# A change to a kernel

A Trainium2 kernel in raw Bass. Each change is traced through the code before it is run; then its result is given, and at the end why.

## The inputs

From the reference program:

~~~python
D_MODEL = 1024
BATCH = 1
SEQ = 256
DEPTH = 2
DEC_BATCH = 8
DEC_SEQ = 8
PAST_LEN = 2048
PAGE_SIZE = 128
CHUNK = 128
D_A = D_MODEL // 2
CH_A = 128
G_A = D_A // CH_A
D_B = D_MODEL // 2
EXPAND_B = 128
H_B = D_B // EXPAND_B
DK_B = EXPAND_B
DV_B = D_B // H_B
HGRN_CHUNK = 64
SPLITS = [D_A, D_A, D_B, D_B, D_B, D_B, D_MODEL, D_MODEL]
IN_COLS = sum(SPLITS)
D_FF = ((8 * D_MODEL // 3 + 127) // 128) * 128
N_EXPERTS = 8
TOP_K = 2
N_DENSE = (DEPTH + 1) // 2
N_MOE = DEPTH // 2
EPS = 1e-6
kernel_name = "gmlp_hgrn2_gated_hybrid_step"
_drawn_inputs = setup_inputs
def setup_inputs(seed: int = 0) -> dict:
    key = jax.random.key(seed)
    ks = jax.random.split(key, 24)
    f32 = jnp.float32
    def nrm(k, shape, scale):
        return jax.random.normal(k, shape, f32) * scale
    def gain(k, shape):
        return 1.0 + 0.05 * jax.random.normal(k, shape, f32)
    return {
        "x_prompt": nrm(ks[0], (BATCH, SEQ, D_MODEL), 1.0),
        "x_sample": nrm(ks[1], (DEC_BATCH, DEC_SEQ, D_MODEL), 1.0),
        "state_hgrn": nrm(ks[2], (DEPTH, DEC_BATCH, H_B, DK_B, DV_B), 0.5),
        "norm_mix_g": gain(ks[3], (DEPTH, D_MODEL)),
        "w_in": nrm(ks[4], (DEPTH, D_MODEL, IN_COLS), D_MODEL ** -0.5),
        "ln_v_g": gain(ks[5], (DEPTH, D_A)),
        "ln_v_b": nrm(ks[6], (DEPTH, D_A), 0.02),
        "w_spatial": nrm(ks[7], (DEPTH, G_A, CHUNK, CHUNK), CHUNK ** -0.5),
        "b_spatial": gain(ks[8], (DEPTH, G_A, CHUNK)),
        "lower_bounds": nrm(ks[9], (DEPTH, D_B), 0.5),
        "hgrn_norm_g": gain(ks[10], (DEPTH, D_B)),
        "w_branch_a": nrm(ks[11], (DEPTH, D_A, D_MODEL), D_A ** -0.5),
        "w_branch_b": nrm(ks[12], (DEPTH, D_B, D_MODEL), D_B ** -0.5),
        "w_out": nrm(ks[13], (DEPTH, D_MODEL, D_MODEL), D_MODEL ** -0.5),
        "norm_ffn_g": gain(ks[14], (DEPTH, D_MODEL)),
        "dense_w_gate": nrm(ks[15], (N_DENSE, D_MODEL, D_FF), D_MODEL ** -0.5),
        "dense_w_up": nrm(ks[16], (N_DENSE, D_MODEL, D_FF), D_MODEL ** -0.5),
        "dense_w_down": nrm(ks[17], (N_DENSE, D_FF, D_MODEL), D_FF ** -0.5),
        "router_w": nrm(ks[18], (N_MOE, D_MODEL, N_EXPERTS), D_MODEL ** -0.5),
        "moe_w_gate": nrm(ks[19], (N_MOE, N_EXPERTS, D_MODEL, D_FF), D_MODEL ** -0.5),
        "moe_w_up": nrm(ks[20], (N_MOE, N_EXPERTS, D_MODEL, D_FF), D_MODEL ** -0.5),
        "moe_w_down": nrm(ks[21], (N_MOE, N_EXPERTS, D_FF, D_MODEL), D_FF ** -0.5),
        "final_norm_g": gain(ks[22], (D_MODEL,)),
    }
def setup_inputs(seed=0):
    import zlib
    import numpy as np
    out = dict(_drawn_inputs(seed))
    spreads = {}
    factors = {}
    for name, (base, spread) in spreads.items():
        noise = np.random.default_rng([zlib.crc32(name.encode()), seed]).standard_normal(out[name].shape)
        drawn = base * np.exp(spread * noise) if base else spread * noise
        out[name] = __import__('jax').numpy.asarray(drawn.astype(out[name].dtype))
    for name, factor in factors.items():
        out[name] = (out[name] * factor).astype(out[name].dtype)
    return out
~~~

## The kernel

This version passes the check below. Parts that the changes do not touch are left out, as marked.

~~~python
import concourse.bass as bass
from concourse import mybir
from contextlib import ExitStack
def hybrid_trunk_program(nc, A, OUT):
    F = mybir.dt.float32
    R = mybir.dt.float32r
    I32 = mybir.dt.int32
    U32 = mybir.dt.uint32
    ALU = mybir.AluOpType
    ACT = mybir.ActivationFunctionType
    D = A["x_prompt"].shape[2]
    TP = A["x_prompt"].shape[1]
    NSEQ, LS = A["x_sample"].shape[0], A["x_sample"].shape[1]
    T = TP + NSEQ * LS
    LAYERS = A["w_in"].shape[0]
    KD = D // 128
    DA = A["ln_v_g"].shape[1]
    H = DA // 128
    FF = A["dense_w_gate"].shape[2]
    KF = FF // 128
    NE = A["router_w"].shape[2]
    TOK = [(0, 128), (128, 128), (256, 64)]
    NT = len(TOK)
# ... lines 24 to 27 left out
    LEVELS = [32, 16, 8, 4, 2, 1]
# ... lines 29 to 31 left out
    AHEAD = 3
# ... lines 33 to 69 left out
    for L in range(LAYERS):
        for sec, i in MIX:
# ... lines 72 to 132 left out
    upper = place("upper_ones", [128, 128])
# ... lines 134 to 136 left out
    bmask = place("sequence_mask", [64, NSEQ])
    r8 = place("row_spread", [LS, NSEQ * LS])
    eps_t = place("eps", [128, 1])
    NROW = 2 * LAYERS * KD + 2 * LAYERS * H
    prow = place("param_rows", [NROW, 128])
    prm = place("param_columns", [128, NROW])
    lbt = place("lower_bound_terms", [128, 5, H])
    wsp = place("spatial_raw", [128, H, 128])
    wst = place("spatial_transposed", [128, H, 128])
    wsd = place("spatial_sample", [64, H, 64])
# ... lines 147 to 150 left out
    sq = place("squares", [128, 2, T])
# ... lines 152 to 155 left out
    bst = place("ln_stats", [128, NT, 6])
    bag = place("ln_mean_var", [128, NT, 2])
# ... lines 158 to 167 left out
    rw = place("router", [128, KD, NE])
# ... lines 169 to 179 left out
    vn = later("v_normed", [128, NT, DA], F, o)
# ... lines 181 to 184 left out
    Z = later("level_product", [128, H, T], F, o); o += W5
    e_at = o
    E = later("level_decay", [128, H, T], F, o); o += W5
    Q = later("query", [128, H, T], F, o); o += W5
    k_at = o
    K = later("key", [128, H, T], F, o); o += W5
    g_at = o
    G = later("log_decay", [128, H, T], F, o); o += W5
    kdt = later("key_decayed_tok", [128, NT, DA], F, o)
    o += 4 * NT * DA
    QE = later("query_decayed", [128, H, T], F, o); o += W5
# ... lines 196 to 201 left out
    bhi = later("b_high", [128, H, T], R, k_at)
    blo = later("b_low", [128, H, T], R, g_at)
# ... lines 204 to 239 left out
    bank = [ctx.enter_context(nc.psum_tensor(f"bank{i}", [128, 512], F)) for i in range(8)]
# ... lines 241 to 246 left out
    act_emptied = sem("act_emptied")
# ... lines 248 to 252 left out
    consts_ready = sem("other_constants_ready")
# ... lines 254 to 256 left out
    router_in = sem("router_in")
# ... lines 258 to 261 left out
    lb_ready = sem("lower_bound_ready")
# ... lines 263 to 273 left out
    wst_psum = sem("spatial_transposed_psum")
    wst_ready = sem("spatial_transposed_ready")
    wsd_psum = sem("spatial_sample_psum")
    wsd_ready = sem("spatial_sample_ready")
    softplus_a = sem("softplus_forget_ready")
    logsig_ready = sem("key_argument_ready")
    bound_arg = sem("bound_argument_ready")
    softplus_b = sem("softplus_bound_ready")
    key_ready = sem("key_ready")
    cum_ready = sem("log_decay_ready")
    expg_ready = sem("decay_ready")
    qdec_ready = sem("query_decayed_ready")
    gap_ready = sem("gap_ready")
    gap_exp = sem("gap_decay_ready")
# ... lines 288 to 290 left out
    var_ready = sem("ln_var_ready")
    dev_ready = sem("ln_deviation_ready")
    vn_scaled = sem("v_scaled_ready")
# ... lines 294 to 308 left out
    pstate_out = sem("prompt_state_out")
    s0_in = [sem(f"sample_state_in_{hd}") for hd in range(H)]
    s0_out = [sem(f"sample_state_out_{hd}") for hd in range(H)]
# ... lines 312 to 314 left out
    s0_ready = sem("sample_state_ready")
    osq_ready = sem("out_squares_ready")
    ostat_psum = sem("out_mean_square_psum")
    oroot_ready = sem("out_root_ready")
    orinv_ready = sem("out_inverse_rms_ready")
    ospread_psum = sem("out_inverse_rms_spread")
    b_ready = sem("b_ready")
    b_high = sem("b_high_ready")
    b_low = sem("b_low_ready")
# ... lines 324 to 390 left out
    GATES_AT, KEYS_AT, SUMS_AT, DECAYS_AT, DIAGONAL_AT, TURN_AT, SCORES_AT, LN_AT, MIX_AT = 2, 3, 4, 5, 6, 7, 7, 8, 10
    STATES_AT, OUT_AT, SAMPLE_AT, ONORM_AT, B_AT = 14, 15, 16, 20, 21
# ... lines 393 to 401 left out
    P_MIX, P_FFN, P_LB, P_HG = 0, LAYERS * KD, 2 * LAYERS * KD, 2 * LAYERS * KD + LAYERS * H
    block = ctx.enter_context(nc.Block())
    @block.sync
    def _(sp):
        sp.dma_start(xt[:, 0:PAIRS, :], A["x_prompt"][0].rearrange("(t p) d -> p t d", p=128)).then_inc(x_in[0], 16)
        sp.dma_start(xt[0:64, PAIRS, :], A["x_sample"].rearrange("b j d -> (b j) d")).then_inc(x_in[1], 16)
        for n, (name, k) in enumerate((("norm_mix_g", KD), ("norm_ffn_g", KD), ("lower_bounds", H), ("hgrn_norm_g", H))):
            r = (P_MIX, P_FFN, P_LB, P_HG)[n]
            sp.dma_start(prow[r:r + LAYERS * k, :], A[name].rearrange("l (k p) -> (l k) p", p=128)).then_inc(rows_in, 16)
# ... lines 411 to 418 left out
        def load_expert(item, e):
            for i, (kind, j, part, k0, kt, c0, cols) in enumerate(ECH):
                for half in range(2):
                    p = 2 * i + half
                    sp.wait_ge(low_done, 2 * NEC * item + (2 * NDENSE + p - RING + 1))
                    sp.dma_start(raw[:, p % RING, 0:kt // 2 * cols].rearrange("p (k n) -> p k n", n=cols),
                                 rows(A["moe_w_" + kind][0, e], k0 + half * (kt // 2), kt // 2, c0, cols)).then_inc(
# ... lines 426 to 437 left out
    def _(pool):
        links = [0]
        def link(ins):
            links[0] += 1
            ins.then_inc(pool_link, 1)
            pool.wait_ge(pool_link, links[0])
        def layer_params(L):
            pool.dma_start(wsp[:], A["w_spatial"][L].rearrange("g t s -> t g s")).then_inc(layer_in, 16)
            pool.dma_start(bsp[:], A["b_spatial"][L].partition_broadcast(128)).then_inc(layer_in, 16)
            pool.dma_start(lng[:], A["ln_v_g"][L].partition_broadcast(128)).then_inc(layer_in, 16)
            pool.dma_start(lnb[:], A["ln_v_b"][L].partition_broadcast(128)).then_inc(layer_in, 16)
        nc.gpsimd.memset(eps_t[:], EPS).then_inc(first_ready, 1)
        nc.gpsimd.memset(ones[:], 1.0).then_inc(first_ready, 1)
        link(nc.gpsimd.memset(ident[:], 0.0))
# ... lines 452 to 459 stand in the diff
                            allow_small_or_imprecise_dtypes=True))
        link(nc.gpsimd.memset(lmask[:], 0))
        link(nc.gpsimd.affine_select(out=lmask[:, 0, :], in_=lmask[:, 0, :], compare_op=ALU.not_equal, fill=1.0, base=0,
                                     pattern=[[-1, 128]], channel_multiplier=1))
        for n, lv in enumerate(LEVELS):
            v = lmask[:, n + 1, :].rearrange("p (b c) -> p b c", c=2 * lv)
            nb = 128 // (2 * lv)
# ... lines 467 to 473 left out
        link(nc.gpsimd.memset(smask[:, TP:T:LS], 0.0))
        link(nc.gpsimd.memset(bmask[:], 1.0))
        link(nc.gpsimd.affine_select(out=bmask[:], in_=bmask[:], compare_op=ALU.is_ge, fill=0.0, base=0,
                                     pattern=[[-LS, NSEQ]], channel_multiplier=1))
        link(nc.gpsimd.affine_select(out=bmask[:], in_=bmask[:], compare_op=ALU.is_ge, fill=0.0, base=LS - 1,
                                     pattern=[[LS, NSEQ]], channel_multiplier=-1))
        nc.gpsimd.tensor_copy(r8[:].rearrange("p (b t) -> p b t", t=LS),
                              ident[0:LS, 0:LS].unsqueeze(1).broadcast_to([LS, NSEQ, LS])).then_inc(consts_ready, 1)
        def load_s0(L, hd):
            pool.dma_start(s0[hd][:], A["state_hgrn"][L, :, hd].rearrange("b p v -> p b v")).then_inc(s0_in[hd], 16)
# ... lines 484 to 489 stand in the diff
            for j, (_, sz) in enumerate(TOK):
                pool.wait_ge(vn_scaled, NT * L + j + 1)
                link(nc.gpsimd.tensor_tensor(vn[0:sz, j, :], vn[0:sz, j, :], lng[0:sz], ALU.mult))
                nc.gpsimd.tensor_tensor(vn[0:sz, j, :], vn[0:sz, j, :], lnb[0:sz], ALU.add).then_inc(vn_ready, 1)
            pool.wait_ge(vn_ready, NT * (L + 1))
            pool.dma_start(OUT["v_rows"][L].rearrange("b j c -> (b j) c"), vn[0:64, PAIRS, :]).then_inc(vrow_out, 16)
            pool.wait_ge(lev_diff, NLEV * (L + 1))
# ... lines 497 to 499 left out
            pool.wait_ge(act_emptied, tile[(L, "value", NT - 1)][3])
# ... lines 501 to 505 left out
            pool.dma_start(OUT["prompt_state"][L, 0].rearrange("h p v -> p h v"), S34[:, 1]).then_inc(pstate_out, 16)
# ... lines 507 to 509 left out
            for hd in range(H):
# ... lines 511 to 513 left out
                pool.wait_ge(s0_ready, H * L + hd + 1)
# ... lines 515 to 522 left out
        pool.wait_ge(pstate_out, 16 * LAYERS)
        pool.dma_start(gfin[:], A["final_norm_g"].partition_broadcast(128)).then_inc(gfin_in, 16)
    @block.scalar
    def _(act):
        links = [0]
        fn = nc.scalar.activation
        def link(ins):
            links[0] += 1
            ins.then_inc(act_link, 1)
            act.wait_ge(act_link, links[0])
        def split_high(c, half):
# ... lines 534 to 538 left out
            fn(whi[:, p % RING, 0:n], raw[:, p % RING, 0:n], ACT.Copy).then_inc(high_done, 1)
        def square(n, j):
            if n == 0:
                act.wait_ge(h_ready, j + 1)
            else:
                L, sec = (n - 1) // 2, ("w_out", "down")[(n - 1) % 2]
                act.wait_ge(dve_emptied, tile[(L, sec, j)][3])
            if 8 * n + j >= 2:
                act.wait_ge(summed, KD * n + j - 1)
            fn(sq[:, j % 2, :], h[:, j, :], ACT.Square).then_inc(squared, 1)
        def norm(n, parts=True):
# ... lines 550 to 552 left out
            fn(rcol[:, 0:PAIRS], bank[4][:, 0:PAIRS], ACT.Sqrt, bias=eps_t[:], scale=1.0 / D)
            fn(rcol[0:64, PAIRS:NT], bank[4][0:64, PAIRS:NT], ACT.Sqrt, bias=eps_t[0:64], scale=1.0 / D).then_inc(
                root_ready, 1)
            if parts:
                for j in range(KD):
                    act.wait_ge(xn_ready, KD * n + j + 1)
                    fn(xh[:, j, :], xn[:, j, :], ACT.Copy).then_inc(xh_ready, 1)
        def empties(L, sec, j, out, f, psz=128, cols=T, scale=1.0):
# ... lines 561 to 571 stand in the diff
            split_high(c, 1)
        act.wait_ge(lb_ready, 1)
        link(fn(lbt[:, 3], lbt[:, 0], ACT.Abs))
        link(fn(lbt[:, 3], lbt[:, 3], ACT.Exp, scale=-1.0))
        fn(lbt[:, 4], lbt[:, 3], ACT.Ln, bias=1.0).then_inc(lb_exp, 1)
        for L in range(LAYERS):
            if L:
                norm(2 * L)
# ... lines 580 to 585 stand in the diff
                elif sec == "q":
                    for j in (2 * part, 2 * part + 1):
                        empties(L, sec, j, Q[:, j, :], ACT.Silu)
                elif sec == "value" and part == 1:
                    for j, (_, sz) in enumerate(TOK):
                        empties(L, sec, j, V[0:sz, j, :], ACT.Copy, sz, DA)
                elif sec == "v" and part == 1:
                    if L:
                        act.wait_ge(vrow_out, 16 * L)
                        act.wait_ge(s0_out[1], 16 * L)
                    for j, (_, sz) in enumerate(TOK):
                        empties(L, sec, j, vn[0:sz, j, :], ACT.Gelu, sz, DA)
# ... lines 598 to 600 left out
                elif sec == "gate_a":
                    for j in (2 * part, 2 * part + 1):
                        empties(L, sec, j, xn[:, j, :], ACT.Tanh, scale=0.5)
                elif sec == "out_gate":
                    if part == 0:
                        act.wait_ge(a_ready, H * (L + 1))
                    for j in (2 * part, 2 * part + 1):
                        empties(L, sec, j, u[:, j, :], ACT.Silu)
# ... lines 609 to 647 stand in the diff
                        fn(kdt[0:sz, j, :], bank[4 + j][0:sz, :], ACT.Copy).then_inc(kdt_ready, 1)
                if SCORES_AT <= i + 1 < SCORES_AT + NLEV:
                    li = i + 1 - SCORES_AT
# ... lines 651 to 660 stand in the diff
                    fn(ahi[:, g], u[:, g], ACT.Copy).then_inc(a_high, 1)
                if i == OUT_AT:
# ... lines 663 to 684 stand in the diff
                        fn(xh[:, j, :], xn[:, j, :], ACT.Copy, scale=0.5).then_inc(merged_high, 1)
            if L % 2 == 0:
                norm(2 * L + 1)
                act.wait_ge(pstate_out, 16 * (L + 1))
                act.wait_ge(vrow_out, 16 * (L + 1))
                for q in s0_out:
                    act.wait_ge(q, 16 * (L + 1))
                for i, (sec, part) in enumerate(FFN):
                    c = first_chunk[(L, "gate")] + i
                    split_high(c + AHEAD, 0)
# ... lines 695 to 703 left out
                    if sec == "up":
                        for j in (0, 1):
                            act.wait_ge(dve_emptied, tile[(L, "up", 2 * part + j)][3])
                            fn(fh[:, 2 * part + j, :], hf[:, j, :], ACT.Copy).then_inc(hid_high, 1)
        norm(2 * LAYERS - 1, parts=False)
        act.wait_ge(pstate_out, 16 * LAYERS)
# ... lines 710 to 712 left out
        for n, (t, hf_) in enumerate(OUTS):
            act.wait_ge(sum_psum, n + 1)
            fn(acc[0:TOK[t][1], t, 512 * hf_:512 * hf_ + 512], bank[ROW_BANK[n]][0:TOK[t][1], :], ACT.Copy).then_inc(
                sum_done, 1)
        for n, (t, hf_) in enumerate(OUTS):
            act.wait_ge(hn_psum, n + 1)
            fn(hn[0:TOK[t][1], t, 512 * hf_:512 * hf_ + 512], bank[ROW_BANK[n]][0:TOK[t][1], :], ACT.Copy).then_inc(
                y_ready, 1)
        act.wait_ge(top_ready, 1)
        fn(g1[:, 0], g1[:, 0], ACT.Exp).then_inc(gap_top, 1)
        def expert_in_high(item):
            for hh in range(2):
                act.wait_ge(xg_psum, 2 * item + hh + 1)
                fn(xeh[:, 4 * hh:4 * hh + 4, :], bank[6 + hh][:], ACT.Copy).then_inc(xg_high, 1)
        def hidden_high(item, j):
            ts = group_tiles(j)
            act.wait_ge(het_psum, NG * item + j + 1)
            fn(heh[:, ts[0]:ts[-1] + 1, :], bank[4 + j % 2][:, 0:128 * len(ts)], ACT.Copy).then_inc(heh_ready, 1)
        def high_of(item, i, half):
# ... lines 732 to 735 left out
            fn(whi[:, p % RING, 0:n], raw[:, p % RING, 0:n], ACT.Copy).then_inc(high_done, 1)
        def chunk(item, i, last, ahead):
# ... lines 738 to 750 left out
            if kind == "up" and closed:
                if j == 1:
                    act.wait_ge(pickt_psum, item + 1)
                    act.wait_ge(sum_psum, NO * item + NO)
                    fn(pickt[:], bank[5][:, 0:T], ACT.Copy).then_inc(pickt_ready, 1)
# ... lines 756 to 761 left out
            if i == NEC - 1:
                act.wait_ge(pe_mark, 2 * NEC * item + (MB + 2 * NEC))
                act.wait_ge(sum_psum, NO * item + NO)
                for hh in range(2):
                    fn(Yh[:, 512 * hh:512 * hh + 512], bank[2 + hh][:], ACT.Copy).then_inc(y_ready, 1)
# ... lines 767 to 782 left out
        for t, (_, sz) in enumerate(TOK):
            act.wait_ge(fsq_ready, t + 1)
            fn(rf[0:sz, t:t + 1], ssf[0:sz, t:t + 1], ACT.Sqrt, bias=eps_t[0:sz], scale=1.0 / D).then_inc(froot_ready, 1)
    @block.vector
    def _(dve):
        links = [0]
        v = nc.vector
        def link(ins):
            links[0] += 1
            ins.then_inc(dve_link, 1)
            dve.wait_ge(dve_link, links[0])
        def split_low(c, half):
            n = piece_width(c)
            p = 2 * c + half
            dve.wait_ge(high_done, p + 1)
            v.tensor_tensor(wlo[:, p % RING, 0:n], raw[:, p % RING, 0:n],
                            whi[:, p % RING, 0:n].bitcast(F), ALU.subtract).then_inc(low_done, 1)
        def add_square(n, j):
            dve.wait_ge(squared, KD * n + j + 1)
            if j == 0:
                if n:
                    dve.wait_ge(stat_psum, n)
                v.tensor_copy(ssum[:], sq[:, 0, :]).then_inc(summed, 1)
            else:
                dve.wait_ge(summed, KD * n + j)
                v.tensor_tensor(ssum[:], ssum[:], sq[:, j % 2, :], ALU.add).then_inc(summed, 1)
        def norm(n, parts=True):
# ... lines 810 to 812 left out
            v.reciprocal(rcol[0:64, PAIRS:NT], rcol[0:64, PAIRS:NT]).then_inc(rinv_ready, 1)
            dve.wait_ge(spread_psum, n + 1)
            for j in range(KD + 1):
                if j < KD:
                    v.scalar_tensor_tensor(out=xn[:, j, :], in0=h[:, j, :], scalar=prm[:, col + j:col + j + 1],
                                           in1=bank[4][:, 0:T], op0=ALU.mult, op1=ALU.mult).then_inc(xn_ready, 1)
                if j and parts:
                    dve.wait_ge(xh_ready, KD * n + j)
                    v.tensor_tensor(xl[:, j - 1, :], xn[:, j - 1, :], xh[:, j - 1, :].bitcast(F),
                                    ALU.subtract).then_inc(xl_ready, 1)
        def waits_tile(L, sec, j):
            b, mark, _, _, _ = tile[(L, sec, j)]
# ... lines 825 to 830 left out
        v.tensor_copy(prm[:], bank[7][:, 0:NROW]).then_inc(prm_ready, 1)
# ... lines 832 to 836 left out
        add_square(0, KD - 1)
        split_low(0, 0)
        split_low(0, 1)
        dve.wait_ge(prm_ready, 1)
        v.tensor_tensor(lbt[:, 0], prm[:, P_LB + H:P_LB + 2 * H], prm[:, P_LB:P_LB + H], ALU.subtract).then_inc(lb_ready, 1)
        norm(0)
        for c in range(1, AHEAD):
            split_low(c, 0)
            split_low(c, 1)
        dve.wait_ge(lb_exp, 1)
        dve.wait_ge(lb_ready, 1)
        link(v.scalar_tensor_tensor(out=lbt[:, 1], in0=lbt[:, 0], scalar=0.0, in1=lbt[:, 4], op0=ALU.min,
                                    op1=ALU.subtract))
        v.tensor_tensor(lbt[:, 2], lbt[:, 1], lbt[:, 0], ALU.subtract).then_inc(lb_ready, 1)
# ... lines 851 to 856 stand in the diff
                                       op0=ALU.mult, op1=ALU.subtract).then_inc(merged_low, 1)
            for i, (sec, part) in enumerate(MIX):
                c = base(L) + i
                split_low(c + AHEAD, 0)
                if sec == "branch_a":
                    for j in range(4 * part, 4 * part + 4):
                        b = waits_tile(L, sec, j)
                        dve.wait_ge(act_emptied, tile[(L, "gate_a", j)][3])
                        v.scalar_tensor_tensor(out=xn[:, j, :], in0=xn[:, j, :], scalar=1.0, in1=b[:, 0:T], op0=ALU.add,
                                               op1=ALU.mult).then_inc(dve_emptied, 1)
                if sec == "branch_b":
                    for j in range(4 * part, 4 * part + 4):
                        b = waits_tile(L, sec, j)
                        dve.wait_ge(act_emptied, tile[(L, "gate_b", j)][3])
                        v.scalar_tensor_tensor(out=tmp[:, j % 2, :], in0=gb[:, j, :], scalar=1.0, in1=b[:, 0:T], op0=ALU.add,
                                               op1=ALU.mult).then_inc(dve_emptied, 1)
                        dve.wait_ge(dve_emptied, tile[(L, sec, j)][3])
                        v.tensor_tensor(xn[:, j, :], xn[:, j, :], tmp[:, j % 2, :], ALU.add).then_inc(merged_ready, 1)
                        if j:
                            merged_low_part(j - 1)
                    if part == 1:
                        merged_low_part(KD - 1)
# ... lines 879 to 908 stand in the diff
                    v.tensor_tensor(E[:], Z[:], G[:], ALU.subtract).then_inc(logsig_ready, 1)
                    dve.wait_ge(logsig_ready, L + 1)
                    if L:
                        for j in range(H):
                            ins = v.tensor_scalar(Z[:, j], Z[:, j], lbt[:, 0, j:j + 1], None, ALU.subtract)
                        ins.then_inc(bound_arg, 1)
                if i == SUMS_AT:
                    dve.wait_ge(logsig_ready, L + 1)
                    if L:
                        dve.wait_ge(softplus_b, L)
                        dve.wait_ge(bound_arg, L)
                        link(v.scalar_tensor_tensor(out=Z[:], in0=Z[:], scalar=0.0, in1=QE[:], op0=ALU.max, op1=ALU.add))
                        for j in range(H):
                            link(v.tensor_scalar(Z[:, j], Z[:, j], lbt[:, 1, j:j + 1], None, ALU.add))
                    for j in range(H):
                        v.tensor_tensor_scan(G[:, j], smask[:], Z[:, j], 0.0, ALU.mult, ALU.add).then_inc(cum_ready, 1)
                if i == DECAYS_AT:
                    dve.wait_ge(cum_ready, H * (L + 1))
                    link(v.tensor_tensor(Z[:, :, 0:TP].rearrange("p h (c t) -> p h c t", t=CH),
                                         G[:, :, CH - 1:TP:CH].unsqueeze(3).broadcast_to([128, H, NPC, CH]),
                                         G[:, :, 0:TP].rearrange("p h (c t) -> p h c t", t=CH), ALU.subtract))
                    v.tensor_tensor(Z[:, :, TP:T].rearrange("p h (c t) -> p h c t", t=LS),
                                    G[:, :, TP + LS - 1:T:LS].unsqueeze(3).broadcast_to([128, H, NSEQ, LS]),
                                    G[:, :, TP:T].rearrange("p h (c t) -> p h c t", t=LS),
                                    ALU.subtract).then_inc(gap_ready, 1)
                    dve.wait_ge(expg_ready, L + 1)
                    link(v.tensor_copy(el[:, :, 0:NPC], E[:, :, CH - 1:TP:CH]))
                    link(v.tensor_copy(el[:, :, NPC:], E[:, :, TP + LS - 1:T:LS]))
                    dve.wait_ge(act_emptied, tile[(L, "q", H - 1)][3])
                    v.tensor_tensor(QE[:], Q[:], E[:], ALU.mult).then_inc(qdec_ready, 1)
                    dve.wait_ge(gap_exp, L + 1)
                    dve.wait_ge(key_ready, L + 1)
                    v.tensor_tensor(Z[:], Z[:], K[:], ALU.mult).then_inc(kdec_ready, 1)
                    if L:
# ... lines 943 to 948 stand in the diff
                    ea, eb, _ = halves(E, LEVELS[li], n)
                    za, zb, _ = halves(Z, LEVELS[li], n)
                    ka, _, _ = halves(K, LEVELS[li], n)
                    _, qb, _ = halves(Q, LEVELS[li], n)
                    dve.wait_ge(lev_exp, NLEV * L + li + 1)
                    if li == 0:
                        dve.wait_ge(kdt_psum, NT * (L + 1))
                    else:
                        dve.wait_ge(score_psum, score_count(L, li + 1))
                    v.tensor_tensor(za, ka, ea, ALU.mult)
                    v.tensor_tensor(zb, qb, eb, ALU.mult).then_inc(lev_prod, 1)
                if SCORES_AT <= i + 1 < SCORES_AT + NLEV:
# ... lines 961 to 963 left out
                    ea, eb, _ = halves(E, LEVELS[li], n)
# ... lines 965 to 969 left out
                    v.tensor_tensor(eb, gb2, ref, ALU.subtract).then_inc(lev_diff, 1)
                if i == DIAGONAL_AT or SCORES_AT < i <= SCORES_AT + NLEV:
# ... lines 972 to 974 left out
                    for p in range(SCORES if lv <= LS // 2 else PAIRS):
                        dve.wait_ge(score_psum, k + p + 1)
                        if li:
                            dve.wait_ge(score_ready, score_count(L, li))
                        if p < PAIRS:
                            v.copy_predicated(sc[:, p], lmask[:, li, :].unsqueeze(1).broadcast_to([128, H, 128]),
                                              bank[4 + p][:].rearrange("p (h t) -> p h t", h=H)).then_inc(score_ready, 1)
                        else:
# ... lines 983 to 998 stand in the diff
                    dve.wait_ge(act_emptied, tile[(L, "u", H - 1)][3])
                    b = bank[7]
                    t1 = tmp[:, g % 2, :]
                    link(v.tensor_tensor(t1[:, 0:TP].rearrange("p (c t) -> p c t", t=128),
                                         b[:, 0:TP].rearrange("p (c t) -> p c t", t=128),
                                         bsp[:, g].unsqueeze(1).broadcast_to([128, PAIRS, 128]), ALU.add))
                    link(v.tensor_tensor(t1[:, TP:T].rearrange("p (c t) -> p c t", t=LS),
                                         b[:, TP:T].rearrange("p (c t) -> p c t", t=LS),
                                         bsp[:, g, 0:LS].unsqueeze(1).broadcast_to([128, NSEQ, LS]), ALU.add))
                    v.tensor_tensor(u[:, g], u[:, g], t1, ALU.mult).then_inc(a_ready, 1)
                    dve.wait_ge(a_high, H * L + g + 1)
                    v.tensor_tensor(alo[:, g], u[:, g], ahi[:, g].bitcast(F), ALU.subtract).then_inc(a_low, 1)
# ... lines 1011 to 1024 left out
                if SAMPLE_AT <= i < SAMPLE_AT + H:
                    hd = i - SAMPLE_AT
                    dve.wait_ge(so_psum, H * L + hd + 1)
                    dve.wait_ge(o_ready, H * L + hd + 1)
                    link(v.tensor_tensor(Q[:, hd, TP:T], Q[:, hd, TP:T], bank[6][:, 0:64], ALU.add))
                    dve.wait_ge(su_psum, H * L + hd + 1)
                    st = s0[hd]
                    for b in range(NSEQ):
                        ins = v.scalar_tensor_tensor(out=st[:, b], in0=st[:, b], scalar=el[:, hd, NPC + b:NPC + b + 1],
                                                     in1=bank[4 + b // 4][:, 128 * (b % 4):128 * (b % 4) + 128],
                                                     op0=ALU.mult, op1=ALU.add)
                    ins.then_inc(s0_ready, 1)
                if i == ONORM_AT:
# ... lines 1038 to 1048 stand in the diff
                    c = first_chunk[(L, "gate")] + i
                    split_low(c + AHEAD, 0)
                    if sec == "up":
                        for j in (0, 1):
                            b = waits_tile(L, sec, 2 * part + j)
                            dve.wait_ge(act_emptied, tile[(L, "gate", 2 * part + j)][3])
                            if part:
                                dve.wait_ge(hid_low, 2 * part)
                            v.tensor_tensor(hf[:, j, :], b[:, 0:T], sg[:, j, :], ALU.mult).then_inc(dve_emptied, 1)
# ... lines 1058 to 1063 left out
                    if sec == "up":
                        for j in (0, 1):
                            dve.wait_ge(hid_high, 2 * part + j + 1)
                            v.tensor_tensor(fl[:, 2 * part + j, :], hf[:, j, :], fh[:, 2 * part + j, :].bitcast(F),
                                            ALU.subtract).then_inc(hid_low, 1)
# ... lines 1069 to 1081 left out
        v.tensor_tensor(g1[:, 0], top[:, :, 1], top[:, :, 0], ALU.subtract).then_inc(top_ready, 1)
# ... lines 1083 to 1112 left out
        def expert_in_low(item):
            for hh in range(2):
                dve.wait_ge(xg_high, 2 * item + hh + 1)
                v.tensor_tensor(xel[:, 4 * hh:4 * hh + 4, :].rearrange("p k s -> p (k s)"), bank[6 + hh][:],
                                xeh[:, 4 * hh:4 * hh + 4, :].rearrange("p k s -> p (k s)").bitcast(F),
                                ALU.subtract).then_inc(xg_low, 1)
        def hidden_low(item, j):
            ts = group_tiles(j)
            dve.wait_ge(heh_ready, NG * item + j + 1)
            v.tensor_tensor(hel[:, ts[0]:ts[-1] + 1, :].rearrange("p k s -> p (k s)"), bank[4 + j % 2][:, 0:128 * len(ts)],
                            heh[:, ts[0]:ts[-1] + 1, :].rearrange("p k s -> p (k s)").bitcast(F),
                            ALU.subtract).then_inc(hel_ready, 1)
        def low_of(item, i, half):
# ... lines 1126 to 1128 left out
            v.tensor_tensor(wlo[:, p % RING, 0:n], raw[:, p % RING, 0:n],
                            whi[:, p % RING, 0:n].bitcast(F), ALU.subtract).then_inc(low_done, 1)
        def chunk(item, i, last, ahead, e=None):
# ... lines 1132 to 1137 left out
            if kind == "up" and closed:
                dve.wait_ge(pe_mark, 2 * NEC * item + (MB + 2 * i + 2))
                dve.wait_ge(gate_emptied, NG * item + (j + 1))
                v.tensor_tensor(He[:, c0:c0 + cols], bank[1 + 2 * (j % 2)][:, 0:cols], sge[:, j % 2, 0:cols],
                                ALU.mult).then_inc(he_ready, 1)
# ... lines 1143 to 1153 left out
            if i == NEC - 1:
                dve.wait_ge(sum_psum, NO * item + NO)
                for hh in range(2):
                    dve.wait_ge(y_ready, 2 * item + (NO + hh + 1))
                    v.tensor_tensor(Yl[:, 512 * hh:512 * hh + 512], bank[2 + hh][:],
                                    Yh[:, 512 * hh:512 * hh + 512].bitcast(F), ALU.subtract).then_inc(y_low, 1)
        def add_sums(item, e):
# ... lines 1161 to 1163 left out
            for n, (t, hf_) in enumerate(OUTS):
# ... lines 1165 to 1167 left out
                v.scalar_tensor_tensor(out=part, in0=bank[SUM_BANK[n]][0:sz, :], scalar=cgate[0:sz, t:t + 1], in1=part,
                                       op0=ALU.mult, op1=ALU.add).then_inc(sum_done, 1)
# ... lines 1170 to 1209 left out
        def square_rows(t, sz):
            v.tensor_tensor_reduce(out=He[0:sz, 0:D], in0=acc[0:sz, t], in1=acc[0:sz, t], scale=1.0, scalar=0.0,
                                   op0=ALU.mult, op1=ALU.add, accum_out=ssf[0:sz, t:t + 1]).then_inc(fsq_ready, 1)
        square_rows(0, TOK[0][1])
        for t, (_, sz) in enumerate(TOK):
# ... lines 1215 to 1222 left out
    def _(pe):
        mm = nc.tensor.matmul
        def opens(L, sec, t):
            b, _, _, _, prev = tile[(L, sec, t)]
# ... lines 1227 to 1229 left out
        def products(L, sec, c, tiles, first, last, mh, ml, k0=0, ready=None, between=None):
            _, kt, cols = chunks[c]
# ... lines 1232 to 1289 left out
        for L in range(LAYERS):
# ... lines 1291 to 1443 left out
        for t, (t0, sz) in enumerate(TOK):
# ... lines 1445 to 1451 left out
        for t, (_, sz) in enumerate(TOK):
# ... lines 1453 to 1455 left out
        for t, (_, sz) in enumerate(TOK):
# ... lines 1457 to 1560 left out
    arrays, ins, outs = {}, {}, {}
    for name, a in inputs.items():
        arrays["in_" + name] = np.ascontiguousarray(a)
        ins[name] = nc.dram_tensor("in_" + name, a.shape, mybir.dt.float32, kind="ExternalInput").ap()
# ... lines 1565 to 1569 left out
~~~

## The check

Each version is built for the chip and then run in the instruction-level simulator with its race detector on. The run must end, and the outputs must be finite and agree with the reference within bounds. A version can fail by a data race, a semaphore race, a deadlock, NaN or inf, wrong values, a read of memory that it has not written, or a refusal by the build. The simulator fills memory that was never written with NaN and refuses most reads of bytes that still belong to an earlier tile. The race detector takes semaphore waits and drains, with what follows from them, as order. Queue order serves between TensorE's matmuls and transposes, except in the row-tile case below; on another engine it does not order a compute instruction's write after an earlier compute instruction's read, whatever the distance. It also counts as data races, when nothing orders them, two engines on one PSUM bank and 32-partition quadrant, reads included; two matmuls from different row tiles of one tiling mode into one bank and quadrant; and two Pool instructions in which different Q7 cores both read or both write the same 16 partitions, the cores being counted from each operand's start partition. A wait on an engine's compute instruction covers its earlier compute instructions. Most reads of SBUF or PSUM bytes last written under another tensor's name are refused, padding included.

## Change 1, to the kernel above

~~~diff
--- before.py
+++ after.py
@@ -452,8 +452,6 @@
         nc.gpsimd.affine_select(out=ident[:], in_=ident[:], compare_op=ALU.not_equal, fill=1.0, base=0,
                                 pattern=[[-1, 128]], channel_multiplier=1).then_inc(first_ready, 1)
         pool.wait_ge(first_ready, 3)
-        layer_params(0)
-        pool.dma_start(rw[:], A["router_w"][0].rearrange("(k p) e -> p k e", p=128)).then_inc(router_in, 16)
         link(nc.gpsimd.affine_select(out=upper[:], in_=ones[:], compare_op=ALU.is_ge, fill=0.0, base=0,
                                      pattern=[[1, 128]], channel_multiplier=-1))
         link(nc.gpsimd.iota(iota[:], pattern=[[1, 128]], base=0, channel_multiplier=0,
@@ -484,6 +482,8 @@
         def spread_values(L, hd):
             nc.gpsimd.tensor_tensor(vex[:], V[0:64, PAIRS, 128 * hd:128 * hd + 128].unsqueeze(1).broadcast_to([64, NSEQ, 128]),
                                     bmask[:].unsqueeze(2).broadcast_to([64, NSEQ, 128]), ALU.mult).then_inc(vex_ready, 1)
+        layer_params(0)
+        pool.dma_start(rw[:], A["router_w"][0].rearrange("(k p) e -> p k e", p=128)).then_inc(router_in, 16)
         pool.wait_ge(consts_ready, 1)
         for L in range(LAYERS):
             pool.wait_ge(layer_in, 64 * (L + 1))
@@ -561,11 +561,12 @@
             b, mark, by, count, _ = tile[(L, sec, j)]
             act.wait_ge(pe_mark, mark)
             fn(out, bank[b][0:psz, 0:cols], f, scale=scale).then_inc(act_emptied, 1)
+        nc.scalar.preload_act_table(ACT.Sqrt)
         act.wait_ge(first_ready, 3)
+        for j in range(KD):
+            square(0, j)
         split_high(0, 0)
         split_high(0, 1)
-        for j in range(KD):
-            square(0, j)
         norm(0)
         for c in range(1, AHEAD):
             split_high(c, 0)
@@ -580,6 +581,45 @@
             for i, (sec, part) in enumerate(MIX):
                 c = base(L) + i
                 split_high(c + AHEAD, 0)
+                if i == GATES_AT:
+                    act.wait_ge(act_emptied, tile[(L, "forget", H - 1)][3])
+                    if L:
+                        act.wait_ge(b_low, H * L)
+                        act.wait_ge(pstate_out, 16 * L)
+                        for q in s0_out:
+                            act.wait_ge(q, 16 * L)
+                    link(fn(Z[:], G[:], ACT.Abs))
+                    link(fn(Z[:], Z[:], ACT.Exp, scale=-1.0))
+                    fn(E[:], Z[:], ACT.Ln, bias=1.0).then_inc(softplus_a, 1)
+                if i == KEYS_AT:
+                    act.wait_ge(logsig_ready, L + 1)
+                    if L == 0:
+                        fn(K[:], E[:], ACT.Exp).then_inc(key_ready, 1)
+                    else:
+                        act.wait_ge(lb_ready, 2)
+                        for j in range(H):
+                            ins = fn(K[:, j], E[:, j], ACT.Exp, bias=lbt[:, 2, j:j + 1])
+                        ins.then_inc(key_ready, 1)
+                        act.wait_ge(bound_arg, L)
+                        link(fn(QE[:], Z[:], ACT.Abs))
+                        link(fn(QE[:], QE[:], ACT.Exp, scale=-1.0))
+                        fn(QE[:], QE[:], ACT.Ln, bias=1.0).then_inc(softplus_b, 1)
+                if i == DECAYS_AT:
+                    act.wait_ge(cum_ready, H * (L + 1))
+                    act.wait_ge(key_ready, L + 1)
+                    fn(E[:], G[:], ACT.Exp).then_inc(expg_ready, 1)
+                    act.wait_ge(gap_ready, L + 1)
+                    fn(Z[:], Z[:], ACT.Exp).then_inc(gap_exp, 1)
+                if SAMPLE_AT < i <= SAMPLE_AT + H:
+                    hd = i - SAMPLE_AT - 1
+                    act.wait_ge(s0_ready, H * L + hd + 1)
+                    if hd >= 2:
+                        act.wait_ge(ostat_psum, H * L + hd - 1)
+                    fn(sq[:, hd % 2, :], Q[:, hd], ACT.Square).then_inc(osq_ready, 1)
+                if i == B_AT:
+                    for hd in range(H):
+                        act.wait_ge(b_ready, H * L + hd + 1)
+                        fn(bhi[:, hd], Q[:, hd], ACT.Copy).then_inc(b_high, 1)
                 if sec == "forget":
                     for j in (2 * part, 2 * part + 1):
                         empties(L, sec, j, G[:, j, :], ACT.Copy)
@@ -609,39 +649,14 @@
                 elif sec == "gate_b":
                     for j in (2 * part, 2 * part + 1):
                         empties(L, sec, j, gb[:, j, :], ACT.Tanh, scale=0.5)
+                if i == LN_AT:
+                    for j, (_, sz) in enumerate(TOK):
+                        act.wait_ge(var_ready, NT * L + j + 1)
+                        fn(bag[0:sz, j, 1:2], bag[0:sz, j, 1:2], ACT.Sqrt, bias=eps_t[0:sz]).then_inc(dev_ready, 1)
                 if sec == "w_out":
                     for j in (2 * part, 2 * part + 1):
                         square(2 * L + 1, j)
                 split_high(c + AHEAD, 1)
-                if i == GATES_AT:
-                    act.wait_ge(act_emptied, tile[(L, "forget", H - 1)][3])
-                    if L:
-                        act.wait_ge(b_low, H * L)
-                        act.wait_ge(pstate_out, 16 * L)
-                        for q in s0_out:
-                            act.wait_ge(q, 16 * L)
-                    link(fn(Z[:], G[:], ACT.Abs))
-                    link(fn(Z[:], Z[:], ACT.Exp, scale=-1.0))
-                    fn(E[:], Z[:], ACT.Ln, bias=1.0).then_inc(softplus_a, 1)
-                if i == KEYS_AT:
-                    act.wait_ge(logsig_ready, L + 1)
-                    if L == 0:
-                        fn(K[:], E[:], ACT.Exp).then_inc(key_ready, 1)
-                    else:
-                        act.wait_ge(lb_ready, 2)
-                        for j in range(H):
-                            ins = fn(K[:, j], E[:, j], ACT.Exp, bias=lbt[:, 2, j:j + 1])
-                        ins.then_inc(key_ready, 1)
-                        act.wait_ge(bound_arg, L)
-                        link(fn(QE[:], Z[:], ACT.Abs))
-                        link(fn(QE[:], QE[:], ACT.Exp, scale=-1.0))
-                        fn(QE[:], QE[:], ACT.Ln, bias=1.0).then_inc(softplus_b, 1)
-                if i == DECAYS_AT:
-                    act.wait_ge(cum_ready, H * (L + 1))
-                    act.wait_ge(key_ready, L + 1)
-                    fn(E[:], G[:], ACT.Exp).then_inc(expg_ready, 1)
-                    act.wait_ge(gap_ready, L + 1)
-                    fn(Z[:], Z[:], ACT.Exp).then_inc(gap_exp, 1)
                 if i == TURN_AT:
                     for j, (_, sz) in enumerate(TOK):
                         act.wait_ge(kdt_psum, NT * L + j + 1)
@@ -651,10 +666,6 @@
                     n = tokens_of(LEVELS[li])
                     act.wait_ge(lev_diff, NLEV * L + li + 1)
                     fn(E[:, :, 0:n], E[:, :, 0:n], ACT.Exp).then_inc(lev_exp, 1)
-                if i == LN_AT:
-                    for j, (_, sz) in enumerate(TOK):
-                        act.wait_ge(var_ready, NT * L + j + 1)
-                        fn(bag[0:sz, j, 1:2], bag[0:sz, j, 1:2], ACT.Sqrt, bias=eps_t[0:sz]).then_inc(dev_ready, 1)
                 if MIX_AT <= i < MIX_AT + H:
                     g = i - MIX_AT
                     act.wait_ge(a_ready, H * L + g + 1)
@@ -663,22 +674,12 @@
                     for hd in range(H):
                         act.wait_ge(o_psum, H * L + hd + 1)
                         fn(Q[:, hd, :], bank[4 + hd][:, 0:T], ACT.Copy).then_inc(o_ready, 1)
-                if SAMPLE_AT < i <= SAMPLE_AT + H:
-                    hd = i - SAMPLE_AT - 1
-                    act.wait_ge(s0_ready, H * L + hd + 1)
-                    if hd >= 2:
-                        act.wait_ge(ostat_psum, H * L + hd - 1)
-                    fn(sq[:, hd % 2, :], Q[:, hd], ACT.Square).then_inc(osq_ready, 1)
                 if i == ONORM_AT:
                     act.wait_ge(ostat_psum, H * (L + 1))
                     sums = bank[7][:, 0:H * NT].rearrange("p (h t) -> p h t", t=NT)
                     fn(orc[:, :, 0:PAIRS], sums[:, :, 0:PAIRS], ACT.Sqrt, bias=eps_t[:], scale=1.0 / 128)
                     fn(orc[0:64, :, PAIRS:NT], sums[0:64, :, PAIRS:NT], ACT.Sqrt, bias=eps_t[0:64],
                        scale=1.0 / 128).then_inc(oroot_ready, 1)
-                if i == B_AT:
-                    for hd in range(H):
-                        act.wait_ge(b_ready, H * L + hd + 1)
-                        fn(bhi[:, hd], Q[:, hd], ACT.Copy).then_inc(b_high, 1)
                 if sec == "branch_b":
                     for j in range(4 * part, 4 * part + 4):
                         act.wait_ge(merged_ready, KD * L + j + 1)
@@ -851,6 +852,9 @@
         for L in range(LAYERS):
             if L:
                 norm(2 * L)
+            def b_low_part(hd, L=L):
+                dve.wait_ge(b_high, H * L + hd + 1)
+                v.tensor_tensor(blo[:, hd], Q[:, hd], bhi[:, hd].bitcast(F), ALU.subtract).then_inc(b_low, 1)
             def merged_low_part(j, L=L):
                 dve.wait_ge(merged_high, KD * L + j + 1)
                 v.scalar_tensor_tensor(out=xl[:, j, :], in0=xn[:, j, :], scalar=0.5, in1=xh[:, j, :].bitcast(F),
@@ -879,30 +883,6 @@
                 if sec == "w_out":
                     for j in (2 * part, 2 * part + 1):
                         add_residual(L, sec, j)
-                if i == B_AT:
-                    for hd in range(H):
-                        dve.wait_ge(ospread_psum, H * L + hd + 1)
-                        link(v.tensor_tensor(Q[:, hd], Q[:, hd], bank[4 + hd][:, 0:T], ALU.mult))
-                        dve.wait_ge(act_emptied, tile[(L, "out_gate", hd)][3])
-                        v.scalar_tensor_tensor(out=Q[:, hd], in0=Q[:, hd],
-                                               scalar=prm[:, P_HG + H * L + hd:P_HG + H * L + hd + 1],
-                                               in1=u[:, hd], op0=ALU.mult, op1=ALU.mult).then_inc(b_ready, 1)
-                if sec == "w_out":
-                    for j in (2 * part, 2 * part + 1):
-                        add_square(2 * L + 1, j)
-                split_low(c + AHEAD, 1)
-                if i == 0:
-                    dve.wait_ge(wst_psum, L + 1)
-                    dve.wait_ge(consts_ready, 1)
-                    v.tensor_tensor(wst[:], bank[7][:].rearrange("p (g t) -> p g t", g=H),
-                                    upper[:].unsqueeze(1).broadcast_to([128, H, 128]), ALU.mult).then_inc(wst_ready, 1)
-                if i == 1:
-                    dve.wait_ge(wsd_psum, L + 1)
-                    for g in range(H):
-                        ins = v.tensor_tensor(wsd[:, g].rearrange("p (b t) -> p b t", t=LS),
-                                              bank[7][0:64, 64 * g:64 * g + 64].rearrange("p (b t) -> p b t", t=LS),
-                                              bmask[:].unsqueeze(2).broadcast_to([64, NSEQ, LS]), ALU.mult)
-                        ins.then_inc(wsd_ready, 1)
                 if i == KEYS_AT:
                     dve.wait_ge(softplus_a, L + 1)
                     link(v.scalar_tensor_tensor(out=Z[:], in0=G[:], scalar=0.0, in1=E[:], op0=ALU.min, op1=ALU.subtract))
@@ -943,6 +923,44 @@
                         dve.wait_ge(s0_out[3], 16 * L)
                     link(v.memset(sc[:], 0.0))
                     link(v.memset(scs[:], 0.0))
+                if i == LN_AT:
+                    for j, (_, sz) in enumerate(TOK):
+                        dve.wait_ge(act_emptied, tile[(L, "v", j)][3])
+                        link(v.bn_stats(bst[0:sz, j, :], vn[0:sz, j, :]))
+                        v.bn_aggr(bag[0:sz, j, :], bst[0:sz, j, :]).then_inc(var_ready, 1)
+                    for j, (_, sz) in enumerate(TOK):
+                        dve.wait_ge(dev_ready, NT * L + j + 1)
+                        link(v.reciprocal(bag[0:sz, j, 1:2], bag[0:sz, j, 1:2]))
+                        v.tensor_scalar(vn[0:sz, j, :], vn[0:sz, j, :], bag[0:sz, j, 0:1], bag[0:sz, j, 1:2],
+                                        ALU.subtract, ALU.mult).then_inc(vn_scaled, 1)
+                if i == B_AT:
+                    dve.wait_ge(s0_out[0], 16 * (L + 1))
+                    for hd in range(H):
+                        dve.wait_ge(ospread_psum, H * L + hd + 1)
+                        link(v.tensor_tensor(Q[:, hd], Q[:, hd], bank[4 + hd][:, 0:T], ALU.mult))
+                        dve.wait_ge(act_emptied, tile[(L, "out_gate", hd)][3])
+                        v.scalar_tensor_tensor(out=Q[:, hd], in0=Q[:, hd],
+                                               scalar=prm[:, P_HG + H * L + hd:P_HG + H * L + hd + 1],
+                                               in1=u[:, hd], op0=ALU.mult, op1=ALU.mult).then_inc(b_ready, 1)
+                if sec == "w_out":
+                    for j in (2 * part, 2 * part + 1):
+                        add_square(2 * L + 1, j)
+                        if hd:
+                            b_low_part(hd - 1)
+                    b_low_part(H - 1)
+                split_low(c + AHEAD, 1)
+                if i == 0:
+                    dve.wait_ge(wst_psum, L + 1)
+                    dve.wait_ge(consts_ready, 1)
+                    v.tensor_tensor(wst[:], bank[7][:].rearrange("p (g t) -> p g t", g=H),
+                                    upper[:].unsqueeze(1).broadcast_to([128, H, 128]), ALU.mult).then_inc(wst_ready, 1)
+                if i == 1:
+                    dve.wait_ge(wsd_psum, L + 1)
+                    for g in range(H):
+                        ins = v.tensor_tensor(wsd[:, g].rearrange("p (b t) -> p b t", t=LS),
+                                              bank[7][0:64, 64 * g:64 * g + 64].rearrange("p (b t) -> p b t", t=LS),
+                                              bmask[:].unsqueeze(2).broadcast_to([64, NSEQ, LS]), ALU.mult)
+                        ins.then_inc(wsd_ready, 1)
                 if SCORES_AT <= i < SCORES_AT + NLEV:
                     li = i - SCORES_AT
                     n = tokens_of(LEVELS[li])
@@ -983,16 +1001,6 @@
                             v.copy_predicated(scs[:], lmask[0:64, li, 0:64].unsqueeze(1).broadcast_to([64, H, 64]),
                                               bank[6][0:64, 0:64 * H].rearrange("p (h t) -> p h t", h=H)).then_inc(
                                                   score_ready, 1)
-                if i == LN_AT:
-                    for j, (_, sz) in enumerate(TOK):
-                        dve.wait_ge(act_emptied, tile[(L, "v", j)][3])
-                        link(v.bn_stats(bst[0:sz, j, :], vn[0:sz, j, :]))
-                        v.bn_aggr(bag[0:sz, j, :], bst[0:sz, j, :]).then_inc(var_ready, 1)
-                    for j, (_, sz) in enumerate(TOK):
-                        dve.wait_ge(dev_ready, NT * L + j + 1)
-                        link(v.reciprocal(bag[0:sz, j, 1:2], bag[0:sz, j, 1:2]))
-                        v.tensor_scalar(vn[0:sz, j, :], vn[0:sz, j, :], bag[0:sz, j, 0:1], bag[0:sz, j, 1:2],
-                                        ALU.subtract, ALU.mult).then_inc(vn_scaled, 1)
                 if MIX_AT <= i < MIX_AT + H:
                     g = i - MIX_AT
                     dve.wait_ge(mix_psum, H * L + g + 1)
@@ -1038,11 +1046,6 @@
                     dve.wait_ge(oroot_ready, L + 1)
                     v.reciprocal(orc[:, :, 0:PAIRS], orc[:, :, 0:PAIRS])
                     v.reciprocal(orc[0:64, :, PAIRS:NT], orc[0:64, :, PAIRS:NT]).then_inc(orinv_ready, 1)
-                if i == B_AT:
-                    dve.wait_ge(s0_out[0], 16 * (L + 1))
-                    for hd in range(H):
-                        dve.wait_ge(b_high, H * L + hd + 1)
-                        v.tensor_tensor(blo[:, hd], Q[:, hd], bhi[:, hd].bitcast(F), ALU.subtract).then_inc(b_low, 1)
             if L % 2 == 0:
                 norm(2 * L + 1)
                 for i, (sec, part) in enumerate(FFN):
~~~

### Trace

1. The diff, in order.
- Pool: `layer_params(0)` and the `rw` load move below the constants (`layer_in`, `router_in`).
- ACT start: `preload_act_table(ACT.Sqrt)` is added, and `square(0, j)` goes before `split_high(0, ·)` (`sq`, `whi`).
- ACT loop: the GATES, KEYS, DECAYS, SAMPLE and B blocks move above the section emptyings, and LN moves above `split_high(c + AHEAD, 1)`.
- DVE: `b_low_part` is defined (`blo`, `b_low`).
- DVE loop: B_AT, the w_out squares, `split_low(…, 1)` and the `wst`/`wsd` blocks move below KEYS, SUMS and DECAYS. LN moves up, the old `blo` loop at the end goes, and calls to `b_low_part` appear.

2. Pool. Can the later loads stall anything? Nothing printed between the old and the new place waits on `layer_in` or `router_in`. The loads are issued before `pool.wait_ge(layer_in, 64 * (L + 1))`, so 4 × 16 = 64 still arrives for L = 0. Closed.

3. ACT start. `square(0, j)` from j = 2 waits `summed >= j - 1`. DVE's `add_square(0, KD - 1)` stands before `split_low(0, 0)`, which waits `high_done`, so DVE needs no split before the squares. The new order matches it. `preload_act_table` has no tensor operand; the Trainium skill does not describe the call, only that a table load is an ACT instruction.

4. ACT GATES, i = 2. Z is read from G after `act_emptied` of the last forget tile. Does that tile come later? The block stood at the same i, with forget emptied by then; if a forget part were at i = 2 the wait would hang, but SPLITS gives D_B = 512, and two parts of two tiles fit i = 0 and 1. The MIX list is left out. KEYS waits `logsig_ready`, given by DVE at i = 3, which itself waits `softplus_a` from ACT at i = 2. DECAYS waits `gap_ready`, which DVE gives before it waits for the q tiles. No cycle appears.

5. LN, i = 8. DVE gives `var_ready` for j = 0..2 and then waits `dev_ready`; ACT waits `var_ready` after its section emptyings, which include any v tile of that i. Closed by `dve.wait_ge(act_emptied, tile[(L, "v", j)][3])`. ACT's SAMPLE at i = 17..20 takes `s0_ready` of hd = 0..3, raised by DVE one i earlier.

6. DVE B_AT, i = 21. For hd = 0..3 it raises `b_ready` 1..4 (L = 0). ACT copies Q to `bhi` and raises `b_high` 1..4. Who now raises `b_low`? The old loop, `v.tensor_tensor(blo[:, hd], …).then_inc(b_low, 1)` over hd at B_AT, is deleted. The only calls left are under `if sec == "w_out":`:
`if hd: b_low_part(hd - 1)` inside `for j`, and `b_low_part(H - 1)` after it.
Here hd is not a loop variable of this block; it holds 3 from the B_AT loop. So a w_out trip would run `b_low_part(2)` twice and `b_low_part(3)` once, and never parts 0 or 1.

7. Does w_out come soon enough? `blo` is the low part of b, the input to branch_b. w_out consumes the merged xh and xl, which come from `merged_ready` and `merged_low` in the branch_b trips. Thus branch_b must finish before w_out in every layer. At B_AT of L = 0, `b_low` stays 0. In branch_b DVE calls `waits_tile(L, sec, 0)`, which waits for PE's products on that tile; PE must first have `blo`. The PE lines and their wait are left out, but `b_low` is the semaphore that signals `blo`. With it at 0, PE waits for DVE while DVE waits for PE's tile. DVE never reaches w_out.

8. Could ACT or Pool free it? ACT in branch_b waits `merged_ready`, which DVE gives only after the tile. Nothing else printed increments `b_low`. Were the count somehow met, `blo[:, 0]` and `blo[:, 1]` would still be unwritten under that name, at `g_at` beneath G.

9. Weighing. The moved ACT and LN blocks hold. The misplaced `b_low_part` calls are certain on every schedule: in layer 0 the second operand of branch_b is never made before it is needed. The forecast is a hang with PE waiting on `b_low` and DVE on a branch_b tile. An unwritten read is the lesser alternative, should the unseen PE wait be looser.

Verdict before the run: it deadlocks (chance of passing: 2 in 100).

### Result

The version deadlocked.

~~~text
DeadlockException: Deadlock detected!
simulate(): machine quiescent with 48 timeline(s) still parked — deadlock:
  core 0 I-1564: parked on SemWait { wait: SyncWait { sync_type: semaphore, id: 156, ant_name: Some("v_scaled_ready"), wait_mode: sem_ge_imm, wait_value: Some(4), wait_reg: None }, receive_overhead_ns: 35 }
  core 0 I-1960: parked on SemWait { wait: SyncWait { sync_type: semaphore, id: 108, ant_name: Some("pe_mark"), wait_mode: sem_ge_imm, wait_value: Some(71), wait_reg: None }, receive_overhead_ns: 8 }
  core 0 I-259: parked on SemWait { wait: SyncWait { sync_type: semaphore, id: 107, ant_name: Some("low_done"), wait_mode: sem_ge_imm, wait_value: Some(51), wait_reg: None }, receive_overhead_ns: 0 }
  core 0 I-4430: parked on SemWait { wait: SyncWait { sync_type: semaphore, id: 106, ant_name: Some("high_done"), wait_mode: sem_ge_imm, wait_value: Some(51), wait_reg: None }, receive_overhead_ns: 7 }
[cut]
~~~

## Trying a fix

Step 6 found it. `high_done` 51 is DVE's `split_low(25, 0)`, 25 = 22 + 3: DVE left `B_AT` with `b_low` at 0. Pool's `v_scaled_ready` 4 is layer 1. `pe_mark` 71 is likely ACT's; PE's line is cut. Both calls belong in `B_AT`.

~~~diff
--- before.py
+++ after.py
@@ -943,10 +943,10 @@
                                                scalar=prm[:, P_HG + H * L + hd:P_HG + H * L + hd + 1],
                                                in1=u[:, hd], op0=ALU.mult, op1=ALU.mult).then_inc(b_ready, 1)
+                        if hd:
+                            b_low_part(hd - 1)
+                    b_low_part(H - 1)
                 if sec == "w_out":
                     for j in (2 * part, 2 * part + 1):
                         add_square(2 * L + 1, j)
-                        if hd:
-                            b_low_part(hd - 1)
-                    b_low_part(H - 1)
                 split_low(c + AHEAD, 1)
                 if i == 0:
~~~

Each layer's `B_AT` trip now raises `b_low` four times, once per `hd`, each after the matching `b_high`. ACT copies `bhi` at the top of the same trip, needing only `b_ready`, so no cycle arises. The wait on `s0_out[0]` still stands before every write to `blo`. The risk left is in what the hang hid: layer 1 under the moved ACT blocks, and races over overlaid bytes. Chance of passing: 88 in 100.

The patched version passed the check.

The pass confirms that raising `b_low` at `B_AT` ends the hang and that both layers then run in the simulator; the patched version was not run on a chip. The patch cures the fault and keeps the change's helper and moved blocks. In that trip `split_low(c + AHEAD, 1)` now follows all four low parts. The end of the trip, where the old loop stood, is another place, not run here. The try's "needing only `b_ready`" is too short: ACT's copies of `bhi` also stand behind `split_high(c + AHEAD, 0)`, whose waits are left out, so that no cycle arises there rests on the pass. ACT as owner of the `pe_mark` wait was a guess at left-out lines.

## Why change 1 failed

The rule comes from the code: a `wait_ge` needs increments issued before whatever depends on it. Before the change, the loop at the end of the `B_AT` trip gave all four `b_low` increments ahead of the branch_b trips.

A chip would hang too: the Trainium skill page on debugging hangs lists unsatisfiable semaphore waits as a cause.

The trace in hindsight. Step 6 decided it.

Step 7's "DVE waits for PE's tile" and step 9's "DVE on a branch_b tile" are false. DVE is parked in `split_low` for chunk 25, before any branch_b tile; the loop likely closes through ACT's wait on `pe_mark`.

Steps 7 and 9 rested on PE's left-out wait for `b_low`, and step 4 on the left-out MIX list. The failing run settles for layer 0 that the GATES, KEYS, DECAYS and LN moves do not stall; the pass of the patched version settles it for layer 1 as well. Step 8's second fault, `blo` parts 0 and 1 never made, is absent from the patched version, which calls all four parts at `B_AT`.

To carry over. When a producer is moved or turned into a helper, check under which `if` and with which loop variable each call ends up, and that no increment a wait needs stands behind work that depends on that wait.
